# A change to a kernel

A Trainium2 kernel in raw Bass. Each change is traced through the code before it is run; then its result is given, and at the end why.

## The inputs

From the reference program:

~~~python
D_MODEL = 1024
BATCH = 1
SEQ = 1024
DEPTH = 1
GMLP_WIDTH = 512
GMLP_GROUPS = 8
GMLP_HEAD = GMLP_WIDTH // GMLP_GROUPS
CHUNK = 128
S5_WIDTH = 256
S5_GROUP_CH = 16
S5_GROUPS = S5_WIDTH // S5_GROUP_CH
S5_STATE = 64
P_TOTAL = 2 * GMLP_WIDTH + S5_WIDTH + 2 * D_MODEL
N_EXPERTS = 16
CAPACITY_FACTOR = 2
EXPERT_FF = 2048
EPS = 1e-6
HEAD_DIM = 128
HEADS_PER_GROUP = 4
DILATION_GROUPS = ((128, 1), (512, 4), (2048, 16))
N_GROUPS = 3
ATT_WIDTH = HEADS_PER_GROUP * HEAD_DIM
QKV_WIDTH = N_GROUPS * ATT_WIDTH
BAND_BLOCK = 128
LRU_WIDTH = D_MODEL
LRU_BLOCKS = 16
LRU_BLOCK_DIM = LRU_WIDTH // LRU_BLOCKS
CONV_WIDTH = 4
LRU_C = 8.0
N_BRANCHES = 2
NORM_EPS = 1e-6
NEG_INF = -1e30
SPLIT_SIZES = (QKV_WIDTH, QKV_WIDTH, QKV_WIDTH, ATT_WIDTH, LRU_WIDTH, LRU_WIDTH, N_BRANCHES * D_MODEL)
IN_WIDTH = 3 * QKV_WIDTH + ATT_WIDTH + 2 * LRU_WIDTH + N_BRANCHES * D_MODEL
_drawn_inputs = setup_inputs
def setup_inputs(seed=0):
    out = dict(first_inputs(seed))
    for name, value in second_inputs(seed + 1).items():
        if name != "x":
            out[name + "_2"] = value
    return out
def setup_inputs(seed=0):
    import zlib
    import numpy as np
    out = dict(_drawn_inputs(seed))
    spreads = {}
    factors = {'norm1_g': 3.227,
     'b_gate': 8.0,
     'gmlp_ln_g': 6.155,
     'gmlp_ln_b': 5.856,
     's5_lam_re': 200.0,
     's5_lam_im': 24.304,
     's5_log_dt': 79.424,
     's5_b_re': 149.784,
     's5_b_im': 140.304,
     's5_c_re': 172.504,
     's5_c_im': 107.4,
     's5_b_glu': 23.855,
     'norm2_g': 4.029,
     'final_g': 2.755,
     'b_mod_2': 4.299,
     'g_pre_2': 3.155,
     'conv_b_2': 6.723,
     'b_rg_2': 64.0,
     'b_ig_2': 64.0,
     'g_post_2': 11.455}
    for name, (base, spread) in spreads.items():
        noise = np.random.default_rng([zlib.crc32(name.encode()), seed]).standard_normal(out[name].shape)
        drawn = base * np.exp(spread * noise) if base else spread * noise
        out[name] = __import__('jax').numpy.asarray(drawn.astype(out[name].dtype))
    for name, factor in factors.items():
        out[name] = (out[name] * factor).astype(out[name].dtype)
    return out
~~~

## The kernel

This version passes the check below. Parts that the changes do not touch are left out, as marked.

~~~python
from contextlib import ExitStack
import concourse.bass as bass
from concourse import mybir
F32 = mybir.dt.float32
F32R = mybir.dt.float32r
U32 = mybir.dt.uint32
ALU = mybir.AluOpType
ACT = mybir.ActivationFunctionType
AX_X = mybir.AxisListType.X
P = 128
SEQ = 1024
DM = 1024
KD = DM // P
NT = SEQ // P
HALF = 512
# ... lines 16 to 25 left out
HEADS = 4
# ... lines 27 to 32 left out
I_S, I_U, I_V, I_MERGE, I_WOUT = 0, 2, 6, 10, 30
# ... lines 34 to 93 left out
N_LRU_PAIRS, UNITS = 17, 6
PAIRS = [("lu", 0), ("lg", 0), ("lg", 1), ("GB", 0), ("lu", 1), ("lg", 2), ("lg", 3), ("GB", 1),
# ... lines 96 to 103 left out
N_PAIRS = len(PAIRS)
GATES = ("lg", "GB", "GA", "gatt")
GATE_ROW = {"lg": 0, "GB": 8, "GA": 16, "gatt": 24}
# ... lines 107 to 118 left out
def product_events(p, i):
    events = [("prod", p, i)]
    if i == 0 and p - 1 in GATE_PAIRS:
        events.append(("act", p - 1))
    if i == 2 and p - 1 in GATE_PAIRS:
        events.append(("spill", p - 1))
    for name, later in (("ymul", JOB_LATER), ("yload", 0)):
        j, rest = divmod(7 * p + i - JOB_AT - later, JOB_STEP)
        if rest == 0 and 0 <= j < N_JOBS:
            events.append((name, j))
    return events
# ... lines 130 to 132 left out
def unit_events(u):
    k, q = query_pair(u) + 1, query_pair(u) + 2
    events = []
    for i in range(4 if u else 0, 7):
        events += product_events(k, i)
    last = u == UNITS - 1
    events += product_events(q, 0) + [("S", u, 0)] + product_events(q, 1) + [("S", u, 1), ("E", u, 0)]
    ahead = 2 if last else 3
    if not last:
        events += product_events(q, 2)
    for tt in range(NT):
        events.append(("PT", u, tt))
        if tt < NT - 1:
            events.append(("E", u, tt + 1))
        if tt < NT - 2:
            events.append(("S", u, tt + 2))
        if tt < 7 - ahead:
            events += product_events(q, tt + ahead)
        elif not last:
# ... lines 152 to 160 stand in the diff
ORDER2 = []
for _p in range(query_pair(0) + 1):
    for _i in range(7):
        ORDER2 += product_events(_p, _i) + recurrent_events(7 * _p + _i + 1)
for _u in range(UNITS):
    ORDER2 += unit_events(_u)
TURN_ORDER = [("B", f, h) for f in range(3) for h in range(2)]
for _i in range(NT):
    TURN_ORDER += [("OT", _i), ("B", 3 + _i // 2, _i % 2)]
TURN_ORDER += [("B", 7, 0), ("B", 7, 1)]
A_ORDER = [("A", f, h) for f in range(8) for h in range(2)]
STATS_AT = {(query_pair(5), 1 + 2 * u): u for u in range(3)}
STATS_AT[query_pair(5) + 1, 4], STATS_AT[N_PAIRS - 1, 1] = 3, 4
FAR_FIRST = TURN_ORDER[1:4]
W_HIGH_AT = {3: (0, 1), 4: (2, 3), 5: (4, 5), 6: (6,)}
def tile_end(slot):
    return 16 * sum(slot_of(i) == slot for i in range(I_PAIR))
SLOT_END = 16 * NE * 24 // 12
class Later:
    def __init__(self, sem, base):
        self.sem, self.base = sem, base
    def wait(self, eng, n):
        eng.wait_ge(self.sem, self.base + n)
class Banks:
    def __init__(self, banks, full, drained):
        self.banks, self.full, self.drained = banks, full, drained
        self.number, self.engine, self.nth, self.count, self.place = {}, [], [], {}, []
    def add(self, key, engine, bank=None):
        n = len(self.engine)
        self.number[key] = n
        self.count[engine] = self.count.get(engine, 0) + 1
# ... lines 192 to 194 left out
    def bank(self, key):
        return self.banks[self.place[self.number[key]]]
    def wait_full(self, eng, key):
        eng.wait_ge(self.full, self.number[key] + 1)
        return self.bank(key)
# ... lines 200 to 204 left out
        before = [m for m in range(n) if self.place[m] == self.place[n]]
# ... lines 206 to 248 left out
    ups("B", 0)
    ups("A", 1)
    ups("B", 1)
# ... lines 252 to 255 left out
        ups("B", f)
    for key in ROUTER_ORDER:
# ... lines 258 to 276 left out
    for tt in range(4):
# ... lines 278 to 280 left out
    for tt in range(4, 8):
        b.add(("V", 0, tt), "act", tt)
    for g in (1, 2):
        for tt in range(8):
# ... lines 285 to 296 left out
    for n, key in enumerate(TURN_ORDER + A_ORDER + [("wo",) + x for x in WOUT_ORDER]):
# ... lines 298 to 302 left out
def build_program(nc, a, out):
    with ExitStack() as ctx:
# ... lines 305 to 383 left out
        osum = small[:, 368:368 + 16]
        msq = small[:, 284:284 + 8]
        root = small[:, 292:292 + 8]
        rinv = small[:, 300:300 + 8]
# ... lines 388 to 519 left out
        yl4 = at(40 * K, 4, SEQ)
        yl_far = [at((16 + 8 * i) * K, KD, SEQ)[:, 0:4, 0:HALF] for i in range(2)]
        yl_far_lo = [hT2_hi[:, 0:4, 0:HALF], hT2_lo[:, 0:4, 0:HALF]]
        sga = at(20 * K, HEADS, SEQ)
# ... lines 524 to 531 left out
        merged2_4 = at(0, 4, SEQ)
        mt2 = [at(48 * K + i * K, SEQ) for i in range(2)]
        xf4 = [at((4 if tt < 4 else 8) * K + tt * K, DM) for tt in range(NT)]
        oS = [at((28 + i) * K, DM) for i in range(4)]
# ... lines 536 to 561 left out
        def yl_raw(c):
            if c < 4:
                return yl4[:, c].rearrange("p (h t) -> p h t", h=2)
            return yl_far[(c - 4) // 2][:, 2 * (c % 2):2 * (c % 2) + 2]
# ... lines 566 to 569 left out
        def halves(view):
            return view.rearrange("p (h t) -> p h t", h=2)
# ... lines 572 to 592 left out
        yld = nc.dram_tensor("yld", [8, P, SEQ], F32, kind="Internal").ap()
        gate_d = nc.dram_tensor("gate_d", [P, DM], F32, kind="Internal").ap()
        tile_loaded = [sem(f"tile_loaded{i}") for i in range(13)]
# ... lines 596 to 615 left out
        squares_done = sem("squares_done")
        msq_ready = sem("msq_ready")
        root_ready = sem("root_ready")
        xn_ready = sem("xn_ready")
        full1, full2 = sem("full1"), sem("full2")
# ... lines 621 to 624 left out
        W_ready, C_ready = sem("W_ready"), sem("C_ready")
        KK_ready = sem("KK_ready")
        states_ready = sem("states_ready")
# ... lines 628 to 658 left out
        out_ready, out_stored = sem("out_ready"), sem("out_stored")
        w_loaded = [Later(slot_loaded[i], SLOT_END) for i in (0, 1)]
        v_loaded = [Later(slot_loaded[i], SLOT_END) for i in (2, 3, 4, 5)]
        late_loaded = [Later(slot_loaded[i], SLOT_END) for i in (6, 7, 8)]
        ga_loaded = [Later(slot_loaded[i], SLOT_END) for i in (9, 10)]
# ... lines 664 to 676 stand in the diff
                                                       Later(act_to_s5, 5))
        late_high, late_split = Later(merged_ready, 16), Later(front_split, len(FRONT_LOW))
        tap_done, ii_done, yl_near_split = Later(hT_high_ready, 16), Later(xs_high_ready, 2 * NE), Later(scB_ready, 1)
        decay_made, shares_ready, shared = Later(silu_c_ready, 1), Later(d_ready, 1), Later(w_ready, 1)
        out_high, out_split = Later(br_high_ready, 15), Later(br_split, 15)
        b1 = Banks(psum, full1, drained1)
        list_fills_1(b1)
        b2 = Banks(psum, full2, drained2)
# ... lines 685 to 705 left out
        def wait_tile(eng, i):
            eng.wait_ge(tile_loaded[slot_of(i)], 16 * loads_in_slot(i))
# ... lines 708 to 722 left out
        def _(sp):
# ... lines 724 to 755 left out
            sp.wait_ge(KK_ready, 1)
# ... lines 757 to 833 left out
            with sp.Fori(0, NE - 1) as e:
                for n in range(NS, 24):
                    sp.wait_ge(slot_used, e * 24 + (n - NS + 1))
                    sp.sem_inc(loads_passed, 1)
                    load_slot(e, n)
                for n in range(NS):
                    sp.wait_ge(slot_used, e * 24 + (n + 24 - NS + 1))
                    sp.sem_inc(loads_passed, 1)
# ... lines 842 to 869 left out
            def load_late(n):
                sp.dma_start(late_raw[n % 3].rearrange("p k n -> p (k n)"), a["wstream"][I_LATE + n]).then_inc(
                    late_loaded[n % 3].sem, 16)
# ... lines 873 to 875 left out
            def load_gate(dst, row, done):
                sp.dma_start(dst, gd[row]).then_inc(done.sem, 16)
# ... lines 878 to 914 left out
            for event in ORDER2:
                kind = event[0]
                if kind == "prod":
                    p, i = event[1:]
                    if i == 6:
                        prod_done.wait(sp, 7 * p + 7)
                        if p + 2 < N_PAIRS:
                            load_weights(p + 2)
                        elif p + 2 == N_PAIRS:
                            for n in range(3):
                                load_late(n)
# ... lines 926 to 934 left out
                        for j in range(4):
                            sp.wait_ge(o_stored[j], 16 * 2 * (u + 1))
                        load_stats(u // 2, u % 2)
                    if p == N_PAIRS - 1 and i == 0:
# ... lines 939 to 958 stand in the diff
                    row = GATE_ROW[PAIRS[p][0]] + 2 * PAIRS[p][1]
                    for f in range(2):
                        t = TEMPS_SET[p]
                        sp.dma_start(halves(gd[row + f]), temps[t][:, 2 * f:2 * f + 2]).then_inc(gates_stored[t].sem, 16)
                elif kind == "yload":
                    j = event[1]
                    c, ts_ = j // 2, slice((j % 2) * HALF, (j % 2 + 1) * HALF)
# ... lines 966 to 972 left out
                    sp.dma_start(y_pair[:, 1], gd[GATE_ROW["lg"] + c][:, ts_]).then_inc(y_loaded.sem, 16)
                elif kind == "ymul":
                    j = event[1]
                    yl_made.wait(sp, j + 1)
                    sp.dma_start(yld[j // 2][:, (j % 2) * HALF:(j % 2 + 1) * HALF], y_pair[:, 0]).then_inc(y_stored.sem, 16)
# ... lines 978 to 981 left out
                elif kind == "O":
# ... lines 983 to 987 left out
                    if g == 0:
                        rows = o[tt * P:(tt + 1) * P, :]
                    elif g == 1:
                        rows = o.rearrange("(b i r) e -> b r i e", b=2, r=4)[tt % 2, tt // 2]
                    else:
                        rows = o.rearrange("(u m) e -> m u e", m=8)[tt]
# ... lines 994 to 1005 stand in the diff
            for f in range(4, 8):
                m = 2 * (f - 4)
                sp.dma_start(temps[m // 4][:, m % 4:m % 4 + 2], halves(gd[GATE_ROW["GB"] + f])).then_inc(gb_loaded[2].sem, 16)
            for key in TURN_ORDER:
# ... lines 1010 to 1016 stand in the diff
                    sp.wait_ge(comb_used, NT)
                    for f in range(2):
                        load_gate(mt2[f], GATE_ROW["GA"] + f, ga_loaded[f])
            b2.wait_full(sp, ("B", 7, 1))
            load_late(10)
# ... lines 1022 to 1024 left out
            for f in range(2, 8):
                sp.wait_ge(merged2_ready, 2 * (f - 1))
                if f == 3:
                    b2.wait_full(sp, ("A", 1, 1))
                    load_late(11)
                load_gate(mt2[f % 2], GATE_ROW["GA"] + f, ga_loaded[f % 2])
# ... lines 1031 to 1040 stand in the diff
            def step(ins):
                n[0] += 1
                ins.then_inc(pool_step, 1)
                pool.wait_ge(pool_step, n[0])
# ... lines 1045 to 1071 left out
            split_tiles(I_MERGE + 4, I_WOUT + 4)
            b1.wait_full(pool, ("B", 7, 1))
# ... lines 1074 to 1101 left out
            pool.sem_inc(ys_settled, 1)
            with pool.Fori(0, NE - 1) as e:
                pool.wait_ge(idx_ready, e + 2)
                pool.wait_ge(xs_turned, e + 1)
                pool.sem_inc(loop_passed, 1)
# ... lines 1107 to 1109 left out
                pool.sem_inc(loop_passed, 1)
# ... lines 1111 to 1113 left out
                pool.sem_inc(ys_settled, 1)
# ... lines 1115 to 1130 left out
            def sums(p):
                a11, s2, s1, s3, a12, s4, a22 = chunk_raw[p % 2]
# ... lines 1133 to 1143 left out
            def late_tile(n):
                raw, hi, lo = late_place(n)
                late_loaded[n % 3].wait(pool, 16 * (n // 3 + 1))
                if n < 3:
                    prod_done.wait(pool, 7 * (N_PAIRS - 1) + (2, 4, 7)[n])
# ... lines 1149 to 1151 left out
            def branch_low(c):
                pool.wait_ge(yl_high_ready, c - 3)
                nc.gpsimd.tensor_tensor(yl_lo(c), yl_raw(c), halves(yl_hi[:, c]).bitcast(F32), ALU.subtract).then_inc(
# ... lines 1155 to 1193 left out
        def _(pe):
# ... lines 1195 to 1290 left out
            def gates_1(name, f):
                w = wait_split_tile(pe, merge_index(f)[name == "GB"])
# ... lines 1293 to 1301 left out
            def up_b(f):
                w_hi = upb_hi[:, 2 * f:2 * f + 2, :] if f < 4 else upb_hi_last[f - 4]
                pe.wait_ge(br_split, 11 + max(0, f - 3))
                for h in range(2):
                    bank = b1.wait_free(pe, ("B", f, h))
# ... lines 1307 to 1312 left out
            pe.wait_ge(C_ready, 1)
            halves = (slice(0, 64), slice(64, P))
            for pair in range(4):
# ... lines 1316 to 1318 left out
                for m4 in range(4):
# ... lines 1320 to 1322 left out
                    for bb, c in ((BBR, CR), (BBI, CI)):
                        last = [mm(o[s], bb[r, dm], c[r, dm, n0:n1].rearrange("p n c -> p (n c)"), start=bb is BBR,
                                   stop=d == 1 and bb is BBI) for s, r in enumerate(halves)]
                    if d == 0:
                        o = [bank[0:16, m4 * P:m4 * P + 16] for bank in banks]
                        for bb, c in ((BBR, CR), (BBI, CI)):
                            last = [mm(o[s], bb[r, 8 + m], c[r, 8 + m, 8], start=False, stop=bb is BBI)
                                    for s, r in enumerate(halves)]
                last[0].then_inc(full1, 1)
                last[1].then_inc(full1, 1)
            gates_1("GB", 0)
# ... lines 1334 to 1340 left out
            for n_ in range(8):
# ... lines 1342 to 1344 left out
                for t in range(4):
                    for s in range(2):
                        g = 2 * q + s
                        last = mm(bank[64 * s:64 * s + 64, t * P:(t + 1) * P], vn[:, 4 * h + t, g * 64:(g + 1) * 64],
# ... lines 1349 to 1355 stand in the diff
                    m = 4 * q + m4
                    o = [bank[:, m4 * P:(m4 + 1) * P] for bank in banks]
                    for s in range(2):
                        mm(o[s], U[:, 2 * m + s, :], T[:, 2 * m + s, :], start=True, stop=False)
                    for d in range(2):
                        dm = 8 * d + m
                        n0 = 0 if d else 1
                        for z, c in ((zR, CR), (zI, CI)):
                            last = [mm(o[s], z[r, dm, 0:P], c[r, dm, n0:n0 + 8].rearrange("p n c -> p (n c)"), start=False,
                                       stop=(d == 1 and c is CI)) for s, r in enumerate(halves)]
# ... lines 1366 to 1383 left out
            gates_1("GB", 1)
# ... lines 1385 to 1387 left out
            for f in range(2, 8):
                gates_1("GA", f)
                gates_1("GB", f)
# ... lines 1391 to 1456 left out
            def mod_row(j, first, end):
# ... lines 1458 to 1461 left out
                for k in range(first, end):
                    rows = ring[:, s_:s_ + 4, k, :] if j else early_mod[:, k, 0:HALF]
# ... lines 1464 to 1490 left out
            def expert(e, another):
# ... lines 1492 to 1527 left out
                for q in range(8):
# ... lines 1529 to 1531 left out
                    for h, s in ((0, 0), (0, 1), (1, 0), (1, 1)):
                        f = 2 * q + s
                        cs = slice(s * DM + h * HALF, s * DM + (h + 1) * HALF)
# ... lines 1535 to 1592 left out
            def product(p, i):
                bank = psum[(0, 1, 2, 3, 0, 2, 3)[i]]
                if p == 0:
                    if i < 4:
                        b2.wait_drained(pe, ("V", 2, i))
                    if i == 1:
                        t_split.wait(pe, 4)
# ... lines 1600 to 1612 left out
                last.then_inc(prod_done.sem, 1)
            for event in ORDER2:
# ... lines 1615 to 1660 left out
                elif kind == "B0":
                    late_split.wait(pe, 1)
                    if event[1] == 0:
                        c11_done.wait(pe, N_PAIRS)
                        post_done.wait(pe, 5 * N_PAIRS)
# ... lines 1666 to 1708 left out
            for n_, (tt, h) in enumerate(WOUT_ORDER):
                bank = b2.wait_free(pe, ("wo", tt, h))
# ... lines 1711 to 1720 left out
        def _(act):
# ... lines 1722 to 1738 left out
            def first_square(tt):
                act.wait_ge(x_moved[tt], 16)
                if tt:
                    act.wait_ge(squares_done, tt)
                fn(junk(0), x1[tt], ACT.Square, accum_out=ssum[:, tt:tt + 1]).then_inc(squares_done, 1)
            def first_roots(h):
                act.wait_ge(msq_ready, h + 1)
                fn(root[:, 4 * h:4 * h + 4], msq[:, 4 * h:4 * h + 4], ACT.Sqrt).then_inc(root_ready, 1)
# ... lines 1747 to 1793 left out
                u_there(j)
            for j in range(8):
                bank = b1.wait_full(act, ("e", j))
                dst = (eI if j // 4 else eR)[:, 4 * (j % 4):4 * (j % 4) + 4, :]
# ... lines 1798 to 1805 stand in the diff
                bank = b1.wait_full(act, (name, f, h))
                if f > 1:
                    act.wait_ge(merged_ready, 2 * f - 1 + h)
                dst = (mt if f else mt0)[:, 2 * h + (name == "GB"), :]
                fn(dst, bank[:], ACT.Sigmoid, bias=col("b_gate", f + 8 * (name == "GB"))).then_inc(drained1["act"], 1)
# ... lines 1811 to 1813 left out
            act.wait_ge(C_ready, 1)
# ... lines 1815 to 1824 left out
            tile_high(I_MERGE + 2)
            gates_there("GB", 0)
            for n_ in range(8):
                h, q = n_ // 4, n_ % 4
                hs = slice(h * HALF, (h + 1) * HALF)
# ... lines 1830 to 1833 left out
            tile_high(I_MERGE + 3)
# ... lines 1835 to 1862 left out
            b1.wait_full(act, ("GB", 7, 1))
# ... lines 1864 to 1882 left out
            def square(tt):
                b1.wait_drained(act, ("wout", tt, 1))
                act.wait_ge(squares_done, 8 + tt)
                fn(junk(1), x2in[tt], ACT.Square, accum_out=ssum[:, tt:tt + 1]).then_inc(squares_done, 1)
# ... lines 1887 to 1894 left out
            def roots(n_, first, end):
                act.wait_ge(msq2_ready, n_)
                fn(root[:, first:end], msq[:, first:end], ACT.Sqrt).then_inc(root2_ready, 1)
            def normal_row(tt):
# ... lines 1899 to 1901 left out
                fn(x2in[tt], x2in[tt], ACT.Identity, scale=rinv[:, tt:tt + 1]).then_inc(xn_ready, 1)
# ... lines 1903 to 1943 left out
            act.wait_ge(squares_done, 15)
            fn(junk(1)[:, 0:HALF], x2in[7][:, 0:HALF], ACT.Square, accum_out=ssum[:, 7:8]).then_inc(squares_done, 1)
# ... lines 1946 to 2023 left out
            act.sem_inc(ys_ready, 1)
# ... lines 2025 to 2053 left out
            for tt in range(NT):
                act.wait_ge(xn_ready, 16 + tt + 1)
                fn(xf3[:, tt, :], xf3[:, tt, :], ACT.Identity, scale=osum[:, tt:tt + 1]).then_inc(xf_ready, 1)
# ... lines 2057 to 2063 left out
            for n_, j in enumerate((0, 2, 1, 3)):
                t_ready.wait(act, n_ + 1)
                fn(t_hi[j], t_raw[j], ACT.Copy).then_inc(t_high_ready.sem, 1)
# ... lines 2067 to 2069 left out
            def chunk_high_part(p, i):
# ... lines 2071 to 2075 left out
                if n_ >= 8:
                    prod_done.wait(act, n_ - 7)
# ... lines 2078 to 2096 left out
            for event in ORDER2:
                kind = event[0]
                if kind == "prod":
                    p, i = event[1:]
                    if i == (2 if p in LATE_START else 0):
                        prod_done.wait(act, 7 * p + 1)
# ... lines 2103 to 2110 left out
                    if i == 4:
                        prod_done.wait(act, 7 * p + 5)
# ... lines 2113 to 2171 left out
                elif kind == "E":
                    m_ = NT * event[1] + event[2]
                    nw = 1 + has_previous(event[1] // 2, event[2])
                    act.wait_ge(sm_ready, m_ + 1)
                    for h in range(2):
                        last = fn(SM[m_ % 2][:, h, 0:nw * P], SM[m_ % 2][:, h, 0:nw * P], ACT.Exp,
                                  bias=nmax[:, m_ % 2, h:h + 1], accum_out=Ost[:, m_ % 4, 258 + h:259 + h])
                    last.then_inc(p_ready, 1)
                elif kind == "PT":
                    m_ = NT * event[1] + event[2]
                    nw = 1 + has_previous(event[1] // 2, event[2])
                    bank = b2.wait_full(act, event)
                    if m_ >= 2:
                        b2.wait_full(act, ("O", (m_ - 2) // NT, (m_ - 2) % NT))
                    fn(PTs[m_ % 2][:, 0:nw].rearrange("p a b c -> p (a b c)"), bank[:, 0:2 * nw * P],
                       ACT.Copy).then_inc(drained2["act"], 1)
                elif kind == "O":
                    m_ = NT * event[1] + event[2]
                    bank = b2.wait_full(act, event)
# ... lines 2191 to 2197 stand in the diff
               ACT.Exp).then_inc(w_ready, 1)
            def shares(tt):
                act.wait_ge(comb_loaded[tt % 4], 32 * (tt // 4 + 1))
                for g in range(3):
# ... lines 2202 to 2218 left out
            b2.wait_full(act, ("B", 7, 1))
# ... lines 2220 to 2229 left out
            for n_, (tt, c) in enumerate(WOUT_ORDER):
                bank = b2.wait_full(act, ("wo", tt, c))
                act.wait_ge(squares_done, 16 + n_)
                fn(ojunk[:, c], bank[:], ACT.Square, accum_out=osum[:, 2 * tt + c:2 * tt + c + 1]).then_inc(squares_done, 1)
                if c:
                    act.wait_ge(msq_ready, 2 + tt + 1)
                    fn(root[:, tt:tt + 1], msq[:, tt:tt + 1], ACT.Sqrt).then_inc(root_ready, 1)
        @block.vector
        def _(dve):
# ... lines 2239 to 2244 left out
            def norm_scale(phase, h):
                c = slice(4 * h, 4 * h + 4)
                dve.wait_ge(squares_done, before_squares(phase, h) + 4)
                v.tensor_scalar(msq[:, c], ssum[:, c], 1.0 / DM, EPS, ALU.mult, ALU.add).then_inc(msq_ready, 1)
# ... lines 2249 to 2251 left out
            tt2, ts, stt = v.tensor_tensor, v.tensor_scalar, v.scalar_tensor_tensor
# ... lines 2253 to 2266 left out
            def tile_low(i):
                if i < I_U:
                    dve.wait_ge(tile_high_ready, i + 1)
                else:
                    dve.wait_ge(tile_high_by_act, HIGH_ON_ACT.index(i) + 1)
                tt2(low_tile(i), raw_tile(i), high_tile(i).bitcast(F32), ALU.subtract).then_inc(front_split, 1)
            def rows_normal(h):
                for tt in range(4 * h, 4 * h + 4):
                    ts(x1[tt], x1[tt], rinv[:, tt:tt + 1], None, ALU.mult).then_inc(xn_ready, 1)
# ... lines 2276 to 2298 left out
            dve.wait_ge(squares_done, 3)
            dve.sem_inc(squares_done, 1)
            dve.wait_ge(squares_done, 4)
            v.tensor_scalar(msq[:, 0:4], ssum[:, 0:4], 1.0 / DM, EPS, ALU.mult, ALU.add).then_inc(msq_ready, 1)
# ... lines 2303 to 2387 left out
            def output_table(ri, d):
# ... lines 2389 to 2398 left out
                if ri:
                    step(stt(C_.rearrange("p m n c -> p (m n c)"), C_.rearrange("p m n c -> p (m n c)"), -1.0,
# ... lines 2401 to 2408 left out
            for d in range(2):
                dms = slice(8 * d, 8 * d + 8)
# ... lines 2411 to 2423 left out
            for d in range(2):
                dms = slice(8 * d, 8 * d + 8)
                cs, put = (slice(0, P - 1), slice(P - 2, None, -1)) if d else (slice(0, P), slice(1, P + 1))
                xR, xI, yR, yI = (q_[:, dms, cs] for q_ in (eR, eI, ER, EI))
                tm = TMP[:, :, cs]
                oR, oI = zR[:, dms, put], zI[:, dms, put]
                step(tt2(tm, xI, yI, ALU.mult))
                step(tt2(oR, xR, yR, ALU.mult))
                step(tt2(oR, oR, tm, ALU.subtract))
# ... lines 2433 to 2443 stand in the diff
                     s5d[0:16].unsqueeze(2).to_broadcast([16, SG, 16]), ALU.mult))
            tile_low(I_MERGE + 1)
            for tt in range(NT):
                b1.wait_drained(dve, ("v", tt))
# ... lines 2448 to 2457 left out
            tt2(KK[0:16, :, 112:128], KK[0:16, :, 112:128], Dt[0:16], ALU.add).then_inc(KK_ready, 1)
            tile_low(I_MERGE + 2)
            dve.wait_ge(ln_there, 16 * 2)
            bank = b1.wait_full(dve, ("zb", 0))
            for q in range(4):
                last = stt(bsB[:, q], bank[:, q * P:(q + 1) * P], ln_b[:, q:q + 1], bsB[:, q], ALU.mult, ALU.add)
            last.then_inc(drained1["dve"], 1)
            b1.wait_drained(dve, ("zb", 0))
            for n_ in range(8):
# ... lines 2467 to 2470 left out
                step(stt(zt.rearrange("p (a b) -> p a b", a=4), bank[:].rearrange("p (a b) -> p a b", a=4), ln_g[:, q:q + 1],
# ... lines 2472 to 2474 left out
                dve.sem_inc(bra_ready, 1)
            for n_ in range(8):
                h, q = n_ // 4, n_ % 4
                hs = slice(h * HALF, (h + 1) * HALF)
# ... lines 2479 to 2481 left out
            def merge_a(f, h):
                m_ = (merged_b if f // 4 else merged_a)[:, f % 4, h * HALF:(h + 1) * HALF]
                bank = b1.wait_full(dve, ("A", f, h))
                b1.wait_drained(dve, ("GA", f, h))
                tt2(m_, bank[:], (mt if f else mt0)[:, 2 * h, :], ALU.mult).then_inc(drained1["dve"], 1)
            def merge_b(f, h):
                m_ = (merged_b if f // 4 else merged_a)[:, f % 4, h * HALF:(h + 1) * HALF]
                bank = b1.wait_full(dve, ("B", f, h))
                b1.wait_drained(dve, ("GB", f, h))
                gate = (mt if f else mt0)[:, 2 * h + 1, :]
                tt2(gate, bank[:], gate, ALU.mult).then_inc(drained1["dve"], 1)
                b1.wait_drained(dve, ("B", f, h))
                tt2(m_, m_, gate, ALU.add).then_inc(merged_ready, 1)
            def merged_low(first, end):
                for j in range(first, end):
                    h, f = j // 8, j % 8
                    hs = slice(h * HALF, (h + 1) * HALF)
                    dve.wait_ge(merged_high_ready, j + 1)
                    src = (merged_b if f // 4 else merged_a)[:, f % 4, hs]
                    tt2(merged_lo[:, f, hs], src, merged_hi[:, f, hs].bitcast(F32), ALU.subtract).then_inc(merged_split, 1)
# ... lines 2502 to 2525 left out
                    for i in range(4):
                        dve.wait_ge(br_high_ready, 12 + i)
                        tt2(upb_lo[:, 8 + 2 * i:10 + 2 * i], upb[:, 8 + 2 * i:10 + 2 * i], upb_hi_last[i].bitcast(F32),
                            ALU.subtract).then_inc(br_split, 1)
# ... lines 2530 to 2539 stand in the diff
                x2 = x2in[tt][:, c * HALF:(c + 1) * HALF]
                tt2(x2, bank[:], x2, ALU.add).then_inc(drained1["dve"], 1)
            def mean_squares(first, end):
                dve.wait_ge(squares_done, 8 + end)
                ts(msq[:, first:end], ssum[:, first:end], 1.0 / DM, EPS, ALU.mult, ALU.add).then_inc(msq2_ready, 1)
            def inverse_roots(n_, first, end):
                dve.wait_ge(root2_ready, n_)
                v.reciprocal(rinv[:, first:end], root[:, first:end]).then_inc(rinv2_ready, 1)
                dve.wait_ge(rinv2_ready, n_)
            def scaled_logits(first, end):
                b1.wait_drained(dve, ("lS", end - 1))
                x = pr[:, first:end]
                step(tt2(x, x, rinv[:, first:end].unsqueeze(2).to_broadcast([P, end - first, NE]), ALU.mult))
            def probabilities(h):
                t_ = slice(4 * h, 4 * h + 4)
# ... lines 2555 to 2606 left out
            dve.wait_ge(squares_done, 16)
# ... lines 2608 to 2610 left out
            ts(msq[:, 7:8], msq[:, 7:8], 1.0 / DM, EPS, ALU.mult, ALU.add).then_inc(msq2_ready, 1)
# ... lines 2612 to 2623 left out
            ts(pr[:, 7, :], bank[:, 0:NE], rinv[:, 7:8], None, ALU.mult).then_inc(drained1["dve"], 1)
# ... lines 2625 to 2655 left out
            stt(idx_gather, codeT[:, 0:1], float(HALF - CAP), moveT[:, 0:1], ALU.add, ALU.add).then_inc(idx_ready, 1)
# ... lines 2657 to 2661 left out
            for e in range(1, NE):
                step(moved(e))
                if e % 4 == 3:
                    dve.sem_inc(drained1["dve"], 1)
            step(stt(idxT[:, 0:NE], codeT, float(HALF - CAP), moveT, ALU.add, ALU.add))
            stt(idx_last, codeT[:, NE - 1:NE], float(HALF - CAP), moveT[:, NE - 1:NE], ALU.add, ALU.add)
            dve.sem_inc(drained1["dve"], 1)
# ... lines 2669 to 2686 left out
            stt(scale, scale, 1.0, cols[:, COLS["pre"][0]:COLS["pre"][0] + 8], ALU.add, ALU.mult).then_inc(mod_ready, 1)
            def expert(e, another):
# ... lines 2689 to 2692 left out
                for c in range(4):
# ... lines 2694 to 2698 left out
                    cs = slice(c * HALF, (c + 1) * HALF)
                    tt2(he[:, cs], psum[4 + c][:], sa[:, cs], ALU.mult).then_inc(he_ready, 1)
# ... lines 2701 to 2744 left out
            def final_scales(h):
# ... lines 2746 to 2749 left out
                stt(q_[:, 1, c], root[:, c], 1.0 / DM, q_[:, 1, c], ALU.mult, ALU.add).then_inc(f_msq, 1)
# ... lines 2751 to 2792 left out
            tt2(t_raw[0], t_raw[2], t_raw[0], ALU.subtract).then_inc(t_ready.sem, 1)
            t_ready.wait(dve, 1)
            tt2(t_raw[2], t_raw[1], t_raw[2], ALU.subtract).then_inc(t_ready.sem, 1)
            t_ready.wait(dve, 2)
            tt2(t_raw[1], t_raw[1], t_raw[0], ALU.subtract).then_inc(t_ready.sem, 1)
            t_ready.wait(dve, 3)
            tt2(t_raw[3], t_raw[3], t_raw[1], ALU.subtract).then_inc(t_ready.sem, 1)
            t_ready.wait(dve, 4)
            for n_, j in enumerate((0, 2, 1, 3)):
                t_high_ready.wait(dve, n_ + 1)
                tt2(t_lo[j], t_raw[j], t_hi[j].bitcast(F32), ALU.subtract).then_inc(t_split.sem, 1)
# ... lines 2804 to 2828 left out
            for event in ORDER2:
                kind = event[0]
                if kind == "prod":
# ... lines 2832 to 2835 left out
                    if i == (2 if p in LATE_START else 1):
                        prod_done.wait(dve, 7 * p + 2)
# ... lines 2838 to 2840 left out
                    if i == 2:
                        prod_done.wait(dve, 7 * p + 3)
                        tt2(v5, quarter_bank(p, psum[2]), u2, ALU.add).then_inc(post_done.sem, 1)
                        post_done.wait(dve, 5 * p + 2)
                    if i > 2:
                        prod_done.wait(dve, 7 * p + i + 1)
# ... lines 2847 to 2872 left out
                elif kind == "gated":
                    c = event[1]
                    dve.wait_ge(act_to_lru, 1 + 2 * c + 1)
                    stt(th, uc, 1.0, th, ALU.add, ALU.mult).then_inc(lru_to_act, 1)
# ... lines 2877 to 2885 left out
                elif kind == "S":
                    u, tt = event[1:]
                    m_ = NT * u + tt
                    nw = 1 + has_previous(u // 2, tt)
                    if m_ >= 2:
                        b2.wait_full(dve, ("PT", (m_ - 2) // NT, (m_ - 2) % NT))
# ... lines 2892 to 2897 left out
                    if m_ >= 4:
                        dve.wait_ge(o_stored[m_ % 4], 16 * (m_ // 4))
                    row_max = Ost[:, m_ % 4, 256:258]
                    step(v.tensor_reduce(row_max, sm, AX_X, ALU.max))
                    ts(nmax[:, m_ % 2, :], row_max, -1.0, None, ALU.mult).then_inc(sm_ready, 1)
# ... lines 2903 to 2906 left out
                elif kind == "y" and event[1] < 4:
                    c = event[1]
                    dve.wait_ge(yl_high_ready, c + 5)
                    tt2(yl_lo(c), yl_raw(c), halves(yl_hi[:, c]).bitcast(F32), ALU.subtract).then_inc(yl_near_split.sem, 1)
            def other_branch(f, h):
                bank = b2.wait_full(dve, ("B", f, h))
                gb_loaded[(f > 2) + (f > 3)].wait(dve, (48, 16, 64)[(f > 2) + (f > 3)])
                tt2(merged2(f, h), bank[:], merged2(f, h), ALU.mult).then_inc(drained2["dve"], 1)
            other_branch(0, 0)
            dve.wait_ge(stats_loaded, 16 * UNITS)
# ... lines 2917 to 2940 left out
            sga_loaded.wait(dve, 64)
            for key in TURN_ORDER[2:]:
                if key[0] == "B":
# ... lines 2944 to 2947 left out
                dve.sem_inc(comb_used, 1)
                ts_ = slice(tt * P, (tt + 1) * P)
                tt2(att[:, :, ts_], bank[:].rearrange("p (h t) -> p h t", h=HEADS), sga[:, :, ts_],
# ... lines 2951 to 2953 left out
            def merged2_low(n_):
                f, h = n_ // 2, n_ % 2
                dve.wait_ge(merged2_high_ready, n_ + 1)
                tt2(merged2_low_part(f, h), merged2(f, h), merged2_hi[:, f, h * HALF:(h + 1) * HALF].bitcast(F32),
# ... lines 2958 to 2963 stand in the diff
                tt2(gate, bank[:], gate, ALU.mult).then_inc(drained2["dve"], 1)
# ... lines 2965 to 2980 stand in the diff
                    continue
                stt(m_, s1, 1.0 / DM, m_, ALU.mult, ALU.add).then_inc(msq_ready, 1)
                dve.wait_ge(root_ready, 2 + tt + 1)
# ... lines 2984 to 2990 stand in the diff
    w_in, w_in2 = f["w_in"][0], f["w_in_2"][0]
    c = {}
    c["x"] = np.ascontiguousarray(f["x"][0])
    def tiles(w):
# ... lines 2995 to 2997 left out
    v0, s0, ga0, gb0 = 4, 8, 10, 18
    upa, upb = tiles(f["w_up_a"][0]), tiles(f["w_up_b"][0])
    st = [wi[s0:s0 + 2], wi[0:4], w_in[:, 512:1024].reshape(4, 2, 128, 512).transpose(0, 2, 1, 3).reshape(4, 128, 1024)]
# ... lines 3001 to 3014 left out
    first = {"lg": gl0, "lu": u0, "GB": m0 + 8, "GA": m0, "gatt": gt0, "Q": q0, "K": k0}
# ... lines 3016 to 3071 left out
~~~

## The check

Each version is built for the chip and then run in the instruction-level simulator with its race detector on. The run must end, and the outputs must be finite and agree with the reference within bounds. A version can fail by a data race, a semaphore race, a deadlock, NaN or inf, wrong values, a read of memory that it has not written, or a refusal by the build. The simulator fills memory that was never written with NaN and refuses most reads of bytes that still belong to an earlier tile. The race detector takes semaphore waits and drains, with what follows from them, as order. Queue order serves between TensorE's matmuls and transposes, except in the row-tile case below; on another engine it does not order a compute instruction's write after an earlier compute instruction's read, whatever the distance. It also counts as data races, when nothing orders them, two engines on one PSUM bank and 32-partition quadrant, reads included; two matmuls from different row tiles of one tiling mode into one bank and quadrant; and two Pool instructions in which different Q7 cores both read or both write the same 16 partitions, the cores being counted from each operand's start partition. A wait on an engine's compute instruction covers its earlier compute instructions. Most reads of SBUF or PSUM bytes last written under another tensor's name are refused, padding included.

## Change 1, to the kernel above

~~~diff
--- before.py
+++ after.py
@@ -152,9 +152,12 @@
             events += product_events(q + 1, tt - 4)
         elif tt >= 6:
             events.append(("B0", tt - 6))
+        columns = {2: (4,), 3: (5, 6), 4: (7,), 5: (0,), 6: (1,), 7: (2, 3)}.get(tt, ()) if last else ()
+        if tt < NT - 1:
+            events += [("y", c) for c in columns]
         events.append(("O", u, tt))
-        if last:
-            events += [("y", c) for c in {2: (4,), 3: (5, 6), 4: (7,), 5: (0,), 6: (1,), 7: (2, 3)}.get(tt, ())]
+        if tt == NT - 1:
+            events += [("y", c) for c in columns]
     if last:
         events += [("act", q), ("spill", q)]
     return events
@@ -664,13 +667,13 @@
         rgig_loaded = Later(slot_loaded[11], SLOT_END)
         out_loaded = [Later(tile_loaded[i], tile_end(i)) for i in (4, 5)]
         gb_loaded = [Later(tile_loaded[i], tile_end(i)) for i in (6, 7, 8)]
-        hs_loaded = [Later(tile_loaded[i], tile_end(i)) for i in (9, 10)]
+        near_loaded, hs_loaded = [Later(tile_loaded[i], tile_end(i)) for i in (9, 0)], Later(tile_loaded[10], tile_end(10))
         y_loaded, y_stored = Later(tile_loaded[11], tile_end(11)), Later(tile_loaded[12], tile_end(12))
         v_stored = [Later(gate_loaded[0], 64), Later(gate_loaded[1], 64)]
         hs_stored, gate_row_moved, sga_loaded = Later(sd_stored, 32), Later(s5_loaded, 16), Later(fg_loaded, 16)
         gates_stored = [Later(scan_loaded, 256), Later(h2_stored, 16 * NT)]
         sums_done, chunk_high, chunk_split = Later(W_ready, 1), Later(merged_high_ready, 16), Later(merged_split, 16)
-        t_ready, t_high_ready, t_split = Later(C_ready, 1), Later(KK_ready, 1), Later(states_ready, 1)
+        t_ready, t_high_ready, t_split = Later(C_ready, 1), Later(KK_ready, 1), Later(states_ready, 2)
         prod_done, p1_copied, c11_done, post_done = (Later(vn_ready, 8), Later(bnv_ready, 1), Later(bns_ready, 1),
                                                      Later(brB_ready, 2))
         gates_made, scanned, gate_row_made, yl_made = (Later(bra_ready, 8), Later(ident_ready, 1), Later(s5_to_act, 2),
@@ -939,20 +942,9 @@
                         prod_done.wait(sp, 7 * p + 1)
                         y_stored.wait(sp, 16 * 16)
                         for c in range(4, 8):
-                            sp.dma_start(yl_raw(c), halves(yld[c])).then_inc(hs_loaded[1].sem, 16)
+                            sp.dma_start(yl_raw(c), halves(yld[c])).then_inc(hs_loaded.sem, 16)
                         for j in range(2):
                             gates_stored[j].wait(sp, stores_to(j, N_PAIRS - 1))
-                    if p == N_PAIRS - 1 and i == 3:
-                        prod_done.wait(sp, 7 * p + 4)
-                        for c in range(4):
-                            sp.dma_start(yl4[:, c], yld[c]).then_inc(hs_loaded[0].sem, 16)
-                    if p == N_PAIRS - 1 and i == 5:
-                        prod_done.wait(sp, 7 * p + 6)
-                        for f in range(4):
-                            load_gate(sga[:, f], GATE_ROW["gatt"] + f, sga_loaded)
-                    if p == N_PAIRS - 1 and i == 6:
-                        for f in range(3):
-                            load_gate(merged2_4[:, f], GATE_ROW["GB"] + f, gb_loaded[0])
                 elif kind == "spill":
                     p = event[1]
                     gates_made.wait(sp, GATE_PAIRS.index(p) + 1)
@@ -994,12 +986,22 @@
                     sp.dma_start(rows, Ost[:, n % 4]).then_inc(o_stored[n % 4], 16)
                     if n + 3 < NT * UNITS:
                         load_value(n + 3)
+                    if u == UNITS - 1 and 2 <= tt < 6:
+                        prod_done.wait(sp, 7 * (N_PAIRS - 1) + 4)
+                        sp.dma_start(yl4[:, tt - 2], yld[tt - 2]).then_inc(near_loaded[tt // 2 - 1].sem, 16)
             for i in range(4):
                 sp.wait_ge(o_stored[i], 16 * 2 * UNITS)
             load_stats(2, 1)
+            prod_done.wait(sp, 7 * N_PAIRS)
+            for f in range(3):
+                load_gate(merged2_4[:, f], GATE_ROW["GB"] + f, gb_loaded[0])
             for tt in range(4):
                 load_combined(tt)
             load_gate(merged2_4[:, 3], GATE_ROW["GB"] + 3, gb_loaded[1])
+            for f in range(4):
+                load_gate(sga[:, f], GATE_ROW["gatt"] + f, sga_loaded)
+            b2.wait_full(sp, ("B", 0, 1))
+            load_late(3)
             sp.dma_start(GATE, gate_d).then_inc(gate_row_moved.sem, 16)
             for j in range(2):
                 gates_stored[j].wait(sp, stores_to(j, N_PAIRS))
@@ -1010,7 +1012,7 @@
                 if key[0] == "OT" and 1 <= key[1] + 1 <= 4:
                     sp.wait_ge(comb_used, key[1] + 1)
                     load_combined(key[1] + 4)
-                if key[0] == "B" and key[2] == 1 and key[1] < 7:
+                if key[0] == "B" and key[2] == 1 and 0 < key[1] < 7:
                     b2.wait_full(sp, key)
                     load_late(key[1] + 3)
                 if key == ("OT", 7):
@@ -1031,10 +1033,14 @@
             b2.wait_full(sp, ("A", 7, 1))
             for tt in range(NT):
                 sp.dma_start(xf4[tt], xfd[tt * P:(tt + 1) * P, :]).then_inc(x_moved[tt], 16)
-            for tt in range(NT):
+            for tt in range(NT - 1):
                 sp.wait_ge(out_ready, tt + 1)
                 sp.dma_start(out[tt * P:(tt + 1) * P, :], xf4[tt]).then_inc(out_stored, 16)
-            sp.wait_ge(out_stored, 16 * NT)
+            for h in range(2):
+                cs = slice(h * HALF, (h + 1) * HALF)
+                sp.wait_ge(out_ready, NT + h)
+                sp.dma_start(out[(NT - 1) * P:, cs], xf4[NT - 1][:, cs]).then_inc(out_stored, 16)
+            sp.wait_ge(out_stored, 16 * (NT + 1))
         @block.gpsimd
         def _(pool):
             n = [0]
@@ -1349,7 +1355,7 @@
                                   wsT[:, g, :], start=True, stop=True)
                 last.then_inc(full1, 1)
             pe.wait_ge(scan_loaded, 32 * TS)
-            pe.wait_ge(states_ready, 1)
+            pe.wait_ge(states_ready, 2)
             for q in range(2):
                 banks = [b1.wait_free(pe, ("y", 2 * q + s)) for s in range(2)]
                 for m4 in range(4):
@@ -1798,8 +1804,9 @@
                 fn(dst.rearrange("p a b -> p (a b)"), bank[:], ACT.Copy).then_inc(drained1["act"], 1)
             tile_high(I_MERGE)
             tile_high(I_MERGE + 1)
-            act.wait_ge(states_ready, 1)
             for tt in range(NT):
+                if tt in (0, 2):
+                    act.wait_ge(states_ready, 1 + tt // 2)
                 bank = b1.wait_full(act, ("v", tt))
                 fn(vn[:, tt, :], bank[:], ACT.Gelu).then_inc(drained1["act"], 1)
             def gate_1(name, f, h):
@@ -2191,7 +2198,10 @@
                     fn(Ost[:, m_ % 4, 0:256], bank[:, 0:256], ACT.Copy).then_inc(drained2["act"], 1)
                 elif kind == "y":
                     c = event[1]
-                    hs_loaded[c // 4].wait(act, 64)
+                    if c < 4:
+                        near_loaded[c // 2].wait(act, 32)
+                    else:
+                        hs_loaded.wait(act, 64)
                     fn(halves(yl_hi[:, c]), yl_raw(c), ACT.Copy).then_inc(yl_high_ready, 1)
             act.wait_ge(d_ready, 1)
             fn(dm_.rearrange("p g t a b -> p (g t a b)"), dm_.rearrange("p g t a b -> p (g t a b)"),
@@ -2433,11 +2443,13 @@
                 step(tt2(tm, xR, yI, ALU.mult))
                 step(tt2(oI, xI, yR, ALU.mult))
                 step(tt2(oI, oI, tm, ALU.add))
+                if d == 0:
+                    dve.sem_inc(states_ready, 1)
+                    tile_low(I_MERGE)
             for z_ in (zR, zI):
                 step(v.memset(z_[:, 0:8, 0], 0.0))
                 last = v.memset(z_[:, 8:16, P - 1], 0.0)
             last.then_inc(states_ready, 1)
-            tile_low(I_MERGE)
             output_table(1, 1)
             v.tensor_copy(M[24], M[23]).then_inc(C_ready, 1)
             step(tt2(Dt[0:16], ident[0:16, 0:16].unsqueeze(1).to_broadcast([16, SG, 16]),
@@ -2530,10 +2542,11 @@
             merge_a(7, 0)
             merged_low(0, 2)
             merge_a(7, 1)
-            merged_low(2, 7)
+            merged_low(2, 4)
             merge_b(7, 0)
+            merged_low(4, 8)
             merge_b(7, 1)
-            merged_low(7, 16)
+            merged_low(8, 16)
             def residual(tt, c):
                 bank = b1.wait_full(dve, ("wout", tt, c))
                 dve.wait_ge(x_moved[tt], 32)
@@ -2958,6 +2971,8 @@
                     ALU.subtract).then_inc(merged2_split, 1)
             for n_, key in enumerate(A_ORDER):
                 f, h = key[1:]
+                if n_:
+                    merged2_low(n_ - 1)
                 bank = b2.wait_full(dve, key)
                 ga_loaded[f % 2].wait(dve, 16 * (f // 2 + 1))
                 gate = mt2[f % 2][:, h * HALF:(h + 1) * HALF]
@@ -2965,16 +2980,16 @@
                 b2.wait_drained(dve, key)
                 b2.wait_drained(dve, ("B", f, h))
                 tt2(merged2(f, h), merged2(f, h), gate, ALU.add).then_inc(merged2_ready, 1)
-                if n_:
-                    merged2_low(n_ - 1)
             merged2_low(15)
             for n_, (tt, c) in enumerate(WOUT_ORDER):
                 cs = slice(c * HALF, (c + 1) * HALF)
-                bank = b2.bank(("wo", tt, c))
-                dve.wait_ge(squares_done, 16 + n_ + 1)
+                bank = b2.wait_full(dve, ("wo", tt, c))
+                if n_ < 8:
+                    dve.wait_ge(squares_done, 16 + n_ + 1)
                 if n_ == 0:
                     gate_row_moved.wait(dve, 32)
                 tt2(oS[tt % 4][:, cs], bank[:], GATE[:, cs], ALU.mult).then_inc(drained2["dve"], 1)
+                dve.wait_ge(squares_done, 16 + n_ + 1)
                 s0, s1, m_ = osum[:, 2 * tt:2 * tt + 1], osum[:, 2 * tt + 1:2 * tt + 2], msq[:, tt:tt + 1]
                 if c == 0:
                     step(ts(m_, s0, 1.0 / DM, EPS, ALU.mult, ALU.add))
@@ -2984,7 +2999,9 @@
                 step(v.reciprocal(rinv[:, tt:tt + 1], root[:, tt:tt + 1]))
                 dve.wait_ge(x_moved[tt], 80)
                 b2.wait_drained(dve, ("wo", tt, 1))
-                stt(xf4[tt], oS[tt % 4], rinv[:, tt:tt + 1], xf4[tt], ALU.mult, ALU.add).then_inc(out_ready, 1)
+                for rows in (slice(0, DM),) if tt < NT - 1 else (slice(0, HALF), slice(HALF, DM)):
+                    stt(xf4[tt][:, rows], oS[tt % 4][:, rows], rinv[:, tt:tt + 1], xf4[tt][:, rows], ALU.mult,
+                        ALU.add).then_inc(out_ready, 1)
 def _layouts(inputs):
     import numpy as np
     f = {k: np.asarray(v) for k, v in inputs.items()}
~~~

### Trace

1. The diff, hunk by hunk.
- H1 `unit_events`: `("y", c)` events move before `("O", u, tt)` for tt<7.
- H2: `near_loaded` (`tile_loaded` 9, 0), `hs_loaded` (10); `t_split` base on `states_ready` 1→2.
- H3 SP: loads of `yl4`, `sga`, `merged2_4[:, 0:3]` leave the product events.
- H4 SP: `yl4[:, tt-2]` is loaded after O stores at tt=2..5; `merged2_4`, `sga` and `load_late(3)` come after the loop.
- H5 SP: turn loop skips `key[1]==0`.
- H6 SP: last output tile stored in halves; `out_ready`, `out_stored`.
- H7 PE: `states_ready` wait 2.
- H8 ACT: `states_ready` waits at tt=0 and 2; `vn`.
- H9 ACT: y waits.
- H10 DVE: extra `sem_inc(states_ready)`; `tile_low(I_MERGE)` moved.
- H11 DVE: `merged_low` ranges.
- H12 DVE: `merged2_low(n_-1)` moved ahead.
- H13 DVE: `wo` bank waits on `squares_done`.
- H14 DVE: last `stt` split in two.

2. H1, H4, H9: can the y events deadlock? ACT order in the last unit: y4, O2, y5, y6, O3, y7, O4, y0, O5, y1, O6, O7, y2, y3.
- y0 waits `near_loaded[0]` for 32. SP issues columns 0 and 1 (`tt // 2 - 1` = 0) after its O2 and O3 stores, which depend on ACT's O2 and O3 copies. Both precede y0.
- y2 waits `near_loaded[1]` for 32, from columns 2 and 3 after O4 and O5. Both precede it.
- y4 waits `hs_loaded` for 64. SP issues those four loads at product (last pair, 0), ahead of y4.
- SP's `prod_done.wait(sp, 7*(N_PAIRS-1)+4)` is product i=3. With `ahead = 2` it is emitted at tt=1, ahead of O2 on PE.
- Each wait is the full sum of the DMAs on that semaphore, so partial increments cannot be confused. `tile_loaded[0]` is based at `tile_end(0)`; its earlier users are taken to finish before these loads.
- y order is still 4,5,6,7,0,1,2,3, so `yl_high_ready` counts `c - 3` and `c + 5` hold.
No cycle forms, and `yl4` keeps the same guard against earlier readers.

3. H3, H4, H5: moved gate loads. The `merged2_4` loads follow `prod_done.wait(sp, 7 * N_PAIRS)`, which equals the old `7*p+7` guard and exceeds the old `7*p+6` for `sga`. Counts stay 48 on `gb_loaded[0]` and 64 on `sga_loaded`.
SP now blocks on `b2.wait_full(sp, ("B", 0, 1))` before the `GATE` load and the `gb_loaded[2]` loads. B(0,1) is second in `TURN_ORDER`. DVE's `other_branch(0, 0)` needs only `gb_loaded[0]`, issued earlier. The PE lines for B(0,1) are left out; previously the `GATE` load and the f≥4 gates were issued before this wait, and their printed consumers are `wo` and f>3, both later. `load_late(3)` is issued once, since `0 < key[1]` removes the loop copy; late indices stay 3, 4..9, 10.

4. H2, H7, H8, H10: `states_ready`. It now rises 1 (after d=0), then 2 (last memset). PE waits 2, `t_split` base 2; consistent. The `sem_inc` is a sequencer instruction, and it follows `step(tt2(oI, oI, tm, ALU.add))`. The DVE `step` body is left out; the Pool form ends in a wait on the instruction's own increment, which would make the increment follow completion.
ACT writes `vn[:, 0]`, `vn[:, 1]` after value 1, while DVE still runs d=1 on `eR, eI, ER, EI, TMP, zR, zI`. Whether `vn[:, 0:2]` overlaps the d=1 operands depends on placement lines that are left out.
`tile_low(I_MERGE)` waits on `tile_high_by_act`; ACT's `tile_high(I_MERGE)` precedes its `states_ready` wait, so DVE is released. `low_tile(I_MERGE)` placement is also left out. `front_split` order is unchanged: I_MERGE still precedes I_MERGE+1.

5. H11: j covers 0-1, 2-3, 4-7, 8-15 in order. j=7 is h=0, f=7 and follows `merge_b(7, 0)`; j=15 follows `merge_b(7, 1)`. Waiting for `merged_high_ready` 8 before `merge_b(7, 1)` would deadlock only if the high copy of j≤7 needed `merged_ready` from (7,1). The ACT lines are left out; the data need of j=7 is (7,0) only.

6. H12: `merged2_low(n_-1)` waits `merged2_high_ready` n_, produced from the add of trip n_-1, already issued. Trip 1 runs low(0), trip 15 low(14), then low(15). It previously ran within the same trip, only later. The wait is reachable, provided the high copy of n_-1 does not wait on add n_; that ACT line is left out.

7. H6, H14: `out_ready` gets 7 + 2 = 9 increments. SP waits 1..7, then 8 and 9. Stores total 9×16 = 144 = `16 * (NT + 1)`. The two `stt` halves touch disjoint columns. This closes.

8. H13: is each `wo` bank still read by one engine at a time? ACT, unchanged:
`bank = b2.wait_full(act, ("wo", tt, c))`, `act.wait_ge(squares_done, 16 + n_)`, then `fn(ojunk[:, c], bank[:], ACT.Square, ...)` increments `squares_done`.
DVE reads the same `bank[:]` in `tt2(oS[...], bank[:], GATE[:, cs], ALU.mult)`. `WOUT_ORDER` has 8 tiles × 2 halves = 16 entries.
- n_=0: DVE waits 17, which is ACT's square 0 complete. Ordered.
- n_=7: waits 24 before the read; ordered. The trailing wait is also 24.
- n_=8: the `if n_ < 8` guard is skipped. DVE knows `squares_done` ≥ 24 (squares 0..7) and `full2` for the bank. ACT's square 8 needs exactly the same two conditions. Other DVE waits from earlier trips: `root_ready` for a finished tt. ACT issues that Sqrt in the same trip, before square 8, so it covers only earlier squares. The wait for 25 comes after the `tt2`.
- n_=15: DVE knows 31; square 15 makes 32; same gap.
In the other direction, ACT's waits are `full2`, `squares_done` and `msq_ready` of earlier trips. `msq_ready` for trip n_-1 is incremented by a DVE `stt` issued before the `tt2` of trip n_, so it does not place square n_ after that read.
The Trainium skill, "PSUM — Partial Sum Buffer", states that two engines on one bank and quadrant collide, read against read included. Both reads cover all 128 partitions of one bank. For n_=8..15 nothing orders them, and the check counts that as a data race.

9. A further consequence: PE frees a `wo` bank by `b2.wait_free`, and the printed drain increment is DVE's `tt2`. For n_≥8 that no longer implies ACT's read finished. It matters only if the bank is refilled, which the left-out lines decide.

10. Weighing. Steps 2, 3 and 7 close on printed lines; steps 4 to 6 rest partly on unprinted lines and show no fault. Step 8 is unordered on every schedule, first at n_=8 in the final `wo` loop, where ACT's Square and DVE's `tt2` read one PSUM bank. The forecast is a failure by data race there.

Verdict before the run: it fails with a data race (chance of passing: 6 in 100).

### Result

The version failed with a data race.

~~~text
PsumBankConflict: PSUM bank conflict (core 0): Activation READ(bank0) and the earlier DVE READ(bank0) both use PSUM bank 0, partitions 0-31, and nothing orders them: the earlier instruction is DVE instruction #1858 and engine Activation is only synchronized with DVE instructions through #1855.
Prior Instruction I-17218 : DVE TensorTensor wait:S[full2]>=283 out=[dt.float32@buffer186_set:[[1024, 128], [1, 512]]] in=[dt.float32@bank0_set:[[512, 128], [1, 512]], dt.float32@buffer1_set:[[1024, 128], [1, 512]]] op=AluOpType.mult  update:S[dve_drained2]++1
Current Instruction I-14229 : ACT Activation wait:S[squares_done]>=24 out=[dt.float32@buffer190_set:[[1024, 128], [1, 512]], dt.float32@buffer2_set+376:[[400, 128], [1, 1]]] in=[dt.float32@bank0_set:[[512, 128], [1, 512]], 0, 1, 0] func=ActivationFunctionType.Square  update:S[squares_done]++1
~~~

## Trying a fix

Step 8 found this fault: ACT's `squares_done` wait of 24 is `n_ == 8`, against DVE's unordered multiply #1858 on bank0. A repair must order both reads; making ACT follow the multiply from trip 8 keeps the early multiply that restoring DVE's wait would undo.

~~~diff
--- before.py
+++ after.py
@@ -2240,4 +2240,6 @@
             for n_, (tt, c) in enumerate(WOUT_ORDER):
                 bank = b2.wait_full(act, ("wo", tt, c))
+                if n_ >= 8:
+                    b2.wait_drained(act, ("wo", tt, c))
                 act.wait_ge(squares_done, 16 + n_)
                 fn(ojunk[:, c], bank[:], ACT.Square, accum_out=osum[:, 2 * tt + c:2 * tt + c + 1]).then_inc(squares_done, 1)
~~~

From trip 8 the Square follows DVE's drain increment; before that the old order holds. No cycle forms: DVE's multiply n_ needs squares only through trip n_-1, and its wait for square n_ comes afterwards. The risks are that `wait_drained`, whose body is left out, behaves differently for ACT, that a bank is refilled after trip 8, or that the split output hides a fault. With 16 fills, likely over eight banks, no refill is expected of a bank filled from trip 8 on. Chance of passing: 88 in 100.

The patched version passed the check.

The pass confirms that ordering ACT's Square after DVE's `tt2` from trip 8 ends the conflict; the patched version was not run on a chip. It cures the fault and keeps the early multiply, giving up the overlap of the two reads. An unconditional `squares_done` wait ahead of the `tt2` would serve too. The forecast guessed at the left-out body of `wait_drained` and at the eight banks. No run tested another hunk alone.

## Why change 1 failed

The rule is the check's: two engines on one PSUM bank and 32-partition quadrant need an order, reads included. Before the change the `squares_done` wait stood ahead of every `tt2` and supplied it. The Trainium skill, "PSUM — Partial Sum Buffer", agrees: colliding reads raise `PSUM_COLLISION`. On a chip the run is therefore at risk of that error and of wrong data whenever the two reads overlap in time.

The trace in hindsight. Step 8 decided it and holds: from trip 8 DVE's wait follows its `tt2`. Step 10 was wrong to say that steps 2 and 3 close on printed lines: step 2 takes the earlier users of `tile_loaded[0]` on trust, and step 3 itself says that PE's lines for B(0,1) are left out.

Steps 2 to 6 leaned on left-out lines (early users of `tile_loaded[0]`, PE's B(0,1), DVE's `step`, `vn` and `low_tile(I_MERGE)` placement, ACT's high copies). The patched version keeps those hunks, and its pass settles them for the simulator only. Step 9's doubt, a refill of a `wo` bank released by DVE's drain alone, was not reported. From trip 8 the patched version still drains a bank before ACT's read, so it relies on no refill there; its pass reports no race from one.

To carry over. When a change moves or makes conditional a wait that precedes a PSUM access, check trip by trip whether another engine reads or writes the same bank and 32-partition quadrant and whether that wait was the order between the two. For two readers, a shared wait on the matmul's fill semaphore orders both after TensorE, not against each other.
